# A change to a kernel

A Trainium2 kernel in raw Bass. Each change is traced through the code before it is run; then its result is given, and at the end why.

## The inputs

From the reference program:

~~~python
D_MODEL = 1024
BATCH = 1
SEQ = 256
DEPTH = 1
N_MIXERS = 2
EPS = 1e-5
CONV_WIDTH = 31
CONF_INNER = D_MODEL
SSM_EXPAND = 2
D_INNER = SSM_EXPAND * D_MODEL
SSM_HEAD_DIM = 64
SSM_HEADS = D_INNER // SSM_HEAD_DIM
SSM_GROUPS = 8
SSM_STATE = 128
SSM_CONV = 4
SSD_CHUNK = 128
SSM_CONV_DIM = D_INNER + 2 * SSM_GROUPS * SSM_STATE
SSM_IN_WIDTH = 2 * D_INNER + 2 * SSM_GROUPS * SSM_STATE + SSM_HEADS
N_EXPERTS = 32
TOP_K = 4
D_FF = D_MODEL
SWIGLU_LIMIT = 7.0
SWIGLU_ALPHA = 1.702
MOE_BLOCK = 256
kernel_name = 'hybrid_conformer_mamba2_moe_adaln'
~~~

The reference program's inputs, by name, type and shape:

~~~text
x: float32 [1, 256, 1024]
c: float32 [1, 1024]
ada_w: float32 [1, 1024, 6144]
ada_b: float32 [1, 6144]
mix_norm_g: float32 [1, 1024]
ffn_norm_g: float32 [1, 1024]
conf_pw1_w: float32 [1, 1024, 2048]
conf_pw1_b: float32 [1, 2048]
conf_dw_w: float32 [1, 31, 1024]
conf_dw_b: float32 [1, 1024]
conf_ln_g: float32 [1, 1024]
conf_ln_b: float32 [1, 1024]
conf_pw2_w: float32 [1, 1024, 1024]
conf_pw2_b: float32 [1, 1024]
ssm_in_w: float32 [0, 1024, 6176]
ssm_conv_w: float32 [0, 4, 4096]
ssm_conv_b: float32 [0, 4096]
ssm_dt_bias: float32 [0, 32]
ssm_a_log: float32 [0, 32]
ssm_d: float32 [0, 32]
ssm_norm_g: float32 [0, 2048]
ssm_out_w: float32 [0, 2048, 1024]
router_w: float32 [1, 1024, 32]
router_b: float32 [1, 32]
exp_w1: float32 [1, 32, 1024, 2048]
exp_b1: float32 [1, 32, 2048]
exp_w2: float32 [1, 32, 1024, 1024]
exp_b2: float32 [1, 32, 1024]
final_norm_g: float32 [1024]
~~~

## The kernel

This version passes the check below. Parts that the changes do not touch are left out, as marked.

~~~python
from contextlib import ExitStack
import concourse.bass as bass
from concourse import mybir
F32 = mybir.dt.float32
BF16 = mybir.dt.bfloat16
I32 = mybir.dt.int32
U32 = mybir.dt.uint32
ALU = mybir.AluOpType
ACT = mybir.ActivationFunctionType
AX = mybir.AxisListType
P = 128
EPS = 1e-5
LIMIT = 7.0
ALPHA = 1.702
TOP_K = 4
# ... lines 16 to 21 stand in the diff
PE_STEPS = 6
BLK = 32
def build_trunk(nc, x, c, ada_w, ada_b, mix_g, ffn_g, pw1_w, pw1_b, dw_w, dw_b, ln_g, ln_b,
                pw2_w, pw2_b, router_w, router_b, exp_w1, exp_b1, exp_w2, exp_b2, final_g, out):
    T, D = x.shape[1], x.shape[2]
    E = router_w.shape[2]
    F = exp_w2.shape[2]
    TAPS = dw_w.shape[1]
    PAD = TAPS - 1
    KT = D // P
    TT = T // P
    H = F // 2
# ... lines 34 to 44 left out
    with ctx:
        def sb(name, shape, dt=F32):
            return ctx.enter_context(nc.sbuf_tensor(name, shape, dt))
# ... lines 48 to 52 left out
        hT = sb("hT", [P, KT, T])
# ... lines 54 to 56 left out
        NB = P // BLK
# ... lines 58 to 60 left out
        UB = 8
# ... lines 62 to 64 left out
        hsplit = arena[:, 0:3 * TT * D // 2].bitcast(BF16).rearrange("p (t a d) -> p a t d", a=3, t=TT)
# ... lines 66 to 73 left out
        onehotT = sb("onehotT", [P, 2, TT, P])
# ... lines 75 to 85 left out
        actT = sb("actT", [P, 8, P])
# ... lines 87 to 95 left out
        ysb = sb("ysb", [P, 2, H])
# ... lines 97 to 105 left out
        b1s = sb("b1s", [3 * E, 2 * F], BF16)
        b1f = sb("b1f", [E, 2 * F])[:, :]
        b1r, b1m = flat[0:E, :], b1f.bitcast(BF16)[:, 0:2 * F]
        b2f = sb("b2f", [P, H])
        g2half = sb("g2half", [P, H])
        pw2b_row = g2half[0:64, :]
        ffng_row = sb("ffng_row", [64, H])
        g2full = sb("g2full", [P, D])
        rw = sb("rw", [P, KT, E])
        rb_row = sb("rb_row", [P, E])
        ident = sb("ident", [P, P])
        mean_of = sb("mean_of", [P, P])
        ones_bf = sb("ones_bf", [P, P], BF16)
        before = sb("before", [P, P], BF16)
# ... lines 120 to 126 stand in the diff
        topi = sb("topi", [P, TT, 8], U32)
        topf = sb("topf", [P, TT, TOP_K])
        negm = sb("negm", [P, TT])
        prob = sb("prob", [P, TT, TOP_K])
        psum4 = sb("psum4", [P, TT])
        rp4 = sb("rp4", [P, TT])
        gatek = sb("gatek", [P, TT, TOP_K])
        hits, gates4 = (flat[:, at:at + TT * TOP_K * E].rearrange("p (t k e) -> p t k e", t=TT, k=TOP_K)
                        for at in (D, D + TT * TOP_K * E))
# ... lines 136 to 138 left out
        over = sb("over", [P, E])
        wide = sb("wide", [P, E + 2], I32)
        extras = sb("extras", [P, 1], I32)
        slot = sb("slot", [P, TT, E + 2])
# ... lines 143 to 145 left out
        ranked = sb("ranked", [P, E])
# ... lines 147 to 152 left out
        over2 = sb("over2", [P, E])
        onehot_bf = sb("onehot_bf", [P, 2, TT, WIDE], BF16)
        bias_of = sb("bias_of", [3 * E, 2, WIDE], BF16)
# ... lines 156 to 164 left out
        bank = [ctx.enter_context(nc.psum_tensor(f"bank{n}", [P, 512], F32)) for n in range(8)]
        S_PS = [bank[6:8], bank[4:6]]
# ... lines 167 to 170 left out
        used = sem("chunks_used")
        s_const, s_const_v = sem("const_ready"), sem("const_v_ready")
# ... lines 173 to 196 left out
        g_clamped, sig_ready, act_ready, aT_done, aT_ready = (sem(n) for n in
            ("g_clamped", "sigmoid_ready", "act_ready", "act_turned", "actT_ready"))
        y_ready, sc_done, acc_done, u_clamped, mid_act = (sem(n) for n in
# ... lines 200 to 202 left out
        s_sum, s_ssq, s_fr, s_fin, s_ff = sem("sum_ready"), sem("sumsq_ready"), sem("final_root"), sem("final_scaled"), sem("final_rstd")
        block = ctx.enter_context(nc.Block())
        C0, MG, PB1, DB, LG, LB, AB, VECS = 0, 8, 16, 32, 40, 48, 56, 72
        def w_slot(n):
            return ring[:, n % RING, :]
# ... lines 208 to 222 stand in the diff
            return 2 if m == WIDE else P // m
        def span(m):
            return D // parts(m)
        def up_to(m, n, r):
            return bank[2 * r + n][:, :] if m == WIDE else bank[n][m * r:m * r + m, 0:span(m)]
        @block.sync
        def _(sp):
            sp.dma_start(acc[:, :, :], x[0].rearrange("(t p) d -> p t d", p=P)).then_inc(s_x, 16)
            pw1_v = pw1_w[0].rearrange("(k p) (h n) -> p h k n", p=P, h=2)
            for n, (what, k) in enumerate(stream):
                if n >= RING:
                    sp.wait_ge(used, n - RING + 1)
                dst = w_slot(n)
                if what == "ada":
                    src = ada_w[0, (k % KT) * P:(k % KT + 1) * P, k // KT * 2048:(k // KT + 1) * 2048]
                elif what == "pw1":
                    dst = dst.rearrange("p (h k n) -> p h k n", h=2, k=KT)
                    src = pw1_v[:, :, :, k * P:(k + 1) * P]
                else:
                    dst = dst.rearrange("p (a n) -> p a n", a=2)
                    two = slice(2 * k * P, (2 * k + 2) * P)
                    src = pw2_w[0, two, :].rearrange("(a p) n -> p a n", p=P)
                sp.dma_start(dst, src).then_inc(landed[n % RING], 16)
                if n == RING - 1:
# ... lines 247 to 249 left out
                    for g in range(2):
                        for j in range(4):
                            at = (g + 1) * 2 * D + j * H
                            sp.dma_start(ada_rows[g][32 * j:32 * j + 32, :],
                                         ada_b[0, at:at + H].partition_broadcast(32)).then_inc(s_ab, 16)
                    for j in range(2):
                        sp.dma_start(ffng_row[32 * j:32 * j + 32, :],
                                     ffn_g[0, j * H:(j + 1) * H].partition_broadcast(32)).then_inc(s_ab, 16)
                        sp.dma_start(pw2b_row[32 * j:32 * j + 32, :],
                                     pw2_b[0, j * H:(j + 1) * H].partition_broadcast(32)).then_inc(s_ab, 16)
                    sp.wait_ge(s_b2z, 1)
                    for r in range(2):
                        sp.dma_start(b2f[64 * r:64 * r + E, :], exp_b2[0, :, r * H:(r + 1) * H]).then_inc(s_b2, 16)
            w1_rows = exp_w1[0].rearrange("e (k p) n -> e k p n", p=P)
            w2_rows = exp_w2[0].rearrange("e (q p a) n -> e q p (a n)", p=P, a=2)
            def expert(i, e):
                for q in range(NCH):
                    sp.wait_ge(used, i * NCH + (CH_EXP + q - RING + 1))
                    if q < KT:
                        dst = w_slot(q)
                        src = w1_rows[bass.ds(e, 1), q, :, :].rearrange("e p n -> (e p) n")
                    else:
                        dst = w_slot(q)
                        src = w2_rows[bass.ds(e, 1), q - KT, :, :].rearrange("e p n -> (e p) n")
                    sp.dma_start(dst, src).then_inc(landed[q], 16)
# ... lines 275 to 289 left out
        def _(pool):
            n = [0]
            def step(ins):
                n[0] += 1
                ins.then_inc(pool_s, 1)
            pool.memset(dwrow, 0.0).then_inc(s_pad, 1)
            pool.memset(b2f[:, :], 0.0).then_inc(s_b2z, 1)
            step(pool.memset(ident[:, :], 0.0))
            step(pool.memset(before[:, :], 1.0))
            pool.wait_ge(pool_s, 2)
            pool.affine_select(out=ident[:, :], in_=ident[:, :], compare_op=ALU.not_equal, fill=1.0,
                               base=0, pattern=[[-1, P]], channel_multiplier=1).then_inc(s_const, 1)
            pool.affine_select(out=before[:, :], in_=before[:, :], compare_op=ALU.is_gt, fill=0.0,
                               base=0, pattern=[[1, P]], channel_multiplier=-1).then_inc(s_const, 1)
            pool.iota(iota_w[:, :], pattern=[[1, WIDE]], base=0, channel_multiplier=0,
                      allow_small_or_imprecise_dtypes=True).then_inc(s_const, 1)
# ... lines 306 to 311 stand in the diff
            pool.memset(ubuf, 0.0).then_inc(s_pad, 1)
            pool.memset(ushift, 0.0).then_inc(s_pad, 1)
            def spread(to, row, landing):
                for j in range(2):
                    pool.partition_broadcast(to[:, j * H:(j + 1) * H], row[32 * j:32 * j + 1, :]).then_inc(landing, 1)
# ... lines 317 to 325 left out
        def _(a):
            n = [0]
            def step(ins):
                n[0] += 1
                ins.then_inc(act_s, 1)
                return n[0]
            def row(v, at, k, landing):
                a.dma_start(vrow[at:at + k, :], v.rearrange("(r b) -> r b", b=P)).then_inc(landing, 16)
# ... lines 334 to 348 left out
            a.activation(fin[:, :], ssq[:, :], ACT.Sqrt, scale=1.0 / D, bias=eps[:, 0:1]).then_inc(s_fr0, 1)
            a.wait_ge(p_vec, 1)
            a.activation(vcol[:, :], bank[0][:, 0:VECS], ACT.Copy).then_inc(v_vec, 1)
# ... lines 352 to 358 left out
            a.wait_ge(used, number["ada", KT - 1] + 1)
            a.activation(modrow[0], bank[7][:, :], ACT.Copy).then_inc(s_row, 1)
# ... lines 361 to 374 left out
            for t in range(KT):
                a.wait_ge(used, number["pw1", t] + 1)
# ... lines 377 to 394 left out
            a.activation(b1s[0:E, :], b1f, ACT.Copy).then_inc(s_bhi, 1)
            a.wait_ge(s_brest, 1)
            a.activation(b1s[E:2 * E, :], b1r, ACT.Copy).then_inc(s_bmid, 1)
            a.activation(b1m, b1r, ACT.Copy).then_inc(s_bmid, 1)
# ... lines 399 to 408 left out
            def h2T_out(t, r, b):
# ... lines 410 to 414 left out
                a.activation(h2T[:, 4 * r:4 * r + 4, :], bank[b][:, :].rearrange("p (k s) -> p k s", k=4),
                             ACT.Copy).then_inc(s_xt, 1)
            def high(t, r):
                a.wait_ge(s_h2, 2 * t + r + 1)
                a.activation(hsplit[:, 0, t, r * H:(r + 1) * H], h2[:, t, r * H:(r + 1) * H], ACT.Copy).then_inc(s_hi, 1)
            def mid(t, r):
                a.wait_ge(s_rest, 2 * t + r + 1)
                a.activation(hsplit[:, 1, t, r * H:(r + 1) * H], h2[:, t, r * H:(r + 1) * H], ACT.Copy).then_inc(s_mid, 1)
# ... lines 423 to 437 left out
            high(1, 1)
            a.dma_start(fng, final_g.partition_broadcast(P)).then_inc(s_fng, 16)
            a.wait_ge(s_negm, TT)
            for t in range(TT):
                a.activation(prob[:, t, :], top[:, t, 0:TOP_K], ACT.Exp, bias=negm[:, t:t + 1],
# ... lines 443 to 449 stand in the diff
                else:
                    a.activation(xg[:, b, :, 0:m], bank[4][:, 0:KT * m].rearrange("p (k s) -> p k s", k=KT),
                                 ACT.Copy).then_inc(xg_ready, 1)
            def oT_out(cnt, b):
                a.wait_ge(oT_done, cnt)
# ... lines 455 to 469 stand in the diff
            def item(it, j, ws):
                i, i2 = it * UNROLL, it * (2 * UNROLL) + 2 * j
                either(a, ws[j + 1], SIZES[j], lambda m: sigmoids(i2, m))
                either(a, ws[j + 2], SIZES[1 - j], lambda m: xg_out(i + (j + 2), 1 - j, m))
                oT_out(i + (j + 2), 1 - j)
# ... lines 475 to 481 stand in the diff
            a.wait_ge(s_seq, 4)
            with a.Fori(0, E // UNROLL) as it:
                ws = widths(a, it)
                for j in range(UNROLL):
                    item(it, j, ws)
            more = a.value_load(extras[0:1, 0:1], min_val=0, max_val=EXTRA)
            with a.If(more > 0):
                with a.Fori(0, more) as i:
                    xw = a.value_load(xwide[0:1, bass.ds(i, 1)], min_val=0, max_val=1)
                    oT_out(i + (E + 2), 0)
                    either(a, xw, REST, lambda m: xg_out(i + (E + 2), 0, m))
                    either(a, xw, REST, lambda m: sigmoids(i * 2 + 2 * E, m))
                    either(a, xw, REST, lambda m: actT_out(i * 2 + 2 * E, m))
            a.activation(fin[:, 0:1], eps[:, :], ACT.Sqrt).then_inc(s_fr, 1)
            for t in range(TT):
                a.wait_ge(acc_done, more * 2 + (2 * E + 2 + t))
                a.activation(ring[:, t, 0:D], acc[:, t, :], ACT.Square, accum_out=ssq[:, t:t + 1]).then_inc(s_ssq, 1)
# ... lines 499 to 504 left out
            a.activation(acc[:, 0, :], fgain, ACT.Copy, scale=frstd[:, 0:1]).then_inc(s_fin, 1)
        @block.vector
        def _(v):
            n = [0]
            def step(ins):
                n[0] += 1
                ins.then_inc(dve, 1)
                return n[0]
            def link(ins):
                v.wait_ge(dve, step(ins))
# ... lines 515 to 520 stand in the diff
            step(v.memset(wide[:, :], 0))
            step(v.memset(seq[:, 0:1], 0))
            step(v.memset(seq[:, 1:2], 1))
            step(v.memset(seq[:, E + 1:E + 2], E + 1))
# ... lines 525 to 531 stand in the diff
            v.wait_ge(dve, n[0])
            step(v.memset(tie[:, 0:1], -float(E * E * E)))
            v.tensor_reduce(eye[:, :], ident[:, :].rearrange("p (j c) -> p c j", j=SHIFTS), AX.X, ALU.add
                            ).then_inc(s_eye, 1)
            v.wait_ge(s_cact, 1)
            v.tensor_copy(cwide[:, :, :], cact[:, :].unsqueeze(2).to_broadcast([P, KT, 32])).then_inc(s_cwide, 1)
            v.wait_ge(s_fr0, 1)
            link(v.reciprocal(frstd[:, :], fin[:, :]))
            for t in range(TT):
                v.tensor_scalar(diag[:, t, :], ident[:, :], frstd[:, t:t + 1], None, ALU.mult).then_inc(s_diag, 1)
# ... lines 542 to 551 left out
            v.tensor_tensor(modcol[:, :].rearrange("p (j q) -> p j q", j=4),
                            bank[0][:, P:P + 16].rearrange("p (q j) -> p j q", j=4),
                            vcol[:, AB:AB + 16].rearrange("p (j q) -> p j q", j=4), ALU.add).then_inc(s_mod, 1)
# ... lines 555 to 558 left out
            for k in range(KT):
                v.tensor_scalar(hT[:, k, :], normed(k), a1[:, k:k + 1], modcol[:, k:k + 1],
                                ALU.mult, ALU.add).then_inc(s_h, 1)
# ... lines 562 to 568 left out
            def tap_weights(t):
                if t >= 2:
                    v.wait_ge(p_taps, t - 1)
                at = NB * (t % 4)
                v.tensor_tensor(taps_w[:, t % 2, 0:PE_STEPS, :, :],
                                wcol[:, t // 4, 0:PE_STEPS, at:at + NB].unsqueeze(3).to_broadcast([P, PE_STEPS, NB, BLK]),
                                eye[:, :].unsqueeze(1).unsqueeze(1).to_broadcast([P, PE_STEPS, NB, BLK]),
                                ALU.mult).then_inc(s_tapw, 1)
            def gated(t):
# ... lines 578 to 580 left out
                v.scalar_tensor_tensor(out=ubuf[:, t % 2, UB:UB + T], in0=bank[1 + t % 2][:, 0:T],
                                       scalar=vcol[:, PB1 + t:PB1 + t + 1], in1=glu[:, t % 2, :],
                                       op0=ALU.add, op1=ALU.mult).then_inc(s_u, 1)
# ... lines 584 to 591 left out
            def late_taps(t):
                last = [0, 0]
                for m in range(LATE):
                    side = m % 2
                    w = dwcol[:, t, m:m + 1]
                    at = UB + PE_STEPS * SHIFTS + m - PAD
# ... lines 598 to 608 left out
            def all_taps(t):
                v.wait_ge(p_taps, t + 1)
                v.tensor_tensor(conv[:, t, :], conv[:, t, :], bank[3 + t % 2][:, 0:T], ALU.add).then_inc(s_conv, 1)
            def sums(t):
# ... lines 613 to 617 left out
                else:
                    v.wait_ge(s_stat, t)
                    v.tensor_tensor(stat[:, 0:T], stat[:, 0:T], conv[:, t, :], ALU.add)
                    v.tensor_tensor(stat[:, T:2 * T], stat[:, T:2 * T], csq[:, t % 2, :], ALU.add).then_inc(s_stat, 1)
# ... lines 622 to 635 left out
            def centre(q):
                v.tensor_tensor(conv[:, 2 * q:2 * q + 2, :], conv[:, 2 * q:2 * q + 2, :],
                                over_tiles(bank[5][:, 0:T], 2), ALU.subtract).then_inc(s_cent, 1)
            v.wait_ge(p_st, 1)
            v.wait_ge(s_m2, 1)
            v.tensor_tensor(lnvar, bank[5][:, T:2 * T], lnvar, ALU.subtract).then_inc(s_var, 1)
# ... lines 642 to 647 left out
            v.wait_ge(used, number["ada", 2 * KT - 1] + 1)
            v.tensor_tensor(modrow[0], bank[6][:, :], ada_rows[0], ALU.add).then_inc(s_row, 1)
            v.wait_ge(s_cent, 4)
            for q in range(4):
                v.tensor_tensor(conv[:, 2 * q:2 * q + 2, :], conv[:, 2 * q:2 * q + 2, :],
                                over_tiles(rstd, 2), ALU.mult).then_inc(s_nrm, 1)
            v.wait_ge(s_row, 2)
            v.wait_ge(s_nrm, 4)
            v.tensor_tensor(gbias_row, modrow[0][0:64, :], pw2b_row, ALU.mult).then_inc(s_gbias, 1)
            v.wait_ge(used, number["ada", 3 * KT - 1] + 1)
            link(v.tensor_tensor(modrow[1], bank[7][:, :], ada_rows[1], ALU.add))
            v.scalar_tensor_tensor(out=modrow[1][0:64, :], in0=modrow[1][0:64, :], scalar=1.0, in1=ffng_row[:, :],
                                   op0=ALU.add, op1=ALU.mult).then_inc(s_row, 1)
            v.wait_ge(s_bhi, 1)
            v.tensor_tensor(b1r, b1f, b1s[0:E, :], ALU.subtract).then_inc(s_brest, 1)
# ... lines 663 to 667 left out
            v.tensor_tensor(b1s[2 * E:3 * E, :], b1r, b1m, ALU.subtract).then_inc(s_b1s, 1)
# ... lines 669 to 673 left out
            v.tensor_tensor(ysb[:, 0, :], b2f[:, :], g2half[:, :], ALU.mult).then_inc(y_ready, 1)
# ... lines 675 to 678 left out
            def residual(t, r, done):
                v.wait_ge(dve, done)
                v.tensor_tensor(acc[:, t, half(r)], acc[:, t, half(r)], h2[:, t, half(r)], ALU.add).then_inc(s_x2, 1)
# ... lines 682 to 684 left out
            def base(t):
                v.wait_ge(s_sq2, 2 * t + 1)
                v.tensor_scalar(base2[:, t:t + 1], ssq2[:, t, 0:1], 1.0 / D, EPS, ALU.mult, ALU.add).then_inc(s_base, 1)
# ... lines 688 to 690 left out
            def modulated(t, r):
                v.scalar_tensor_tensor(out=h2[:, t, half(r)], in0=h2[:, t, half(r)], scalar=rstd2[:, t:t + 1],
                                       in1=sh2_row[:, half(r)], op0=ALU.mult, op1=ALU.add).then_inc(s_h2, 1)
# ... lines 694 to 698 left out
            def low(t, r):
                v.wait_ge(s_mid, 2 * t + r + 1)
                v.tensor_tensor(hsplit[:, 2, t, half(r)], h2[:, t, half(r)], hsplit[:, 1, t, half(r)],
                                ALU.subtract).then_inc(s_lov, 1)
            def logits(t):
                v.wait_ge(p_log, t + 1)
                v.tensor_tensor(logit[:, t, :], bank[7][:, t * E:(t + 1) * E], rb_row[:, :], ALU.add).then_inc(s_logit, 1)
                v.wait_ge(s_logit, t + 1)
            def choose(t):
                link(v.max(top[:, t, :], logit[:, t, :]))
                v.tensor_scalar(negm[:, t:t + 1], top[:, t, 0:1], -1.0, None, ALU.mult).then_inc(s_negm, 1)
# ... lines 710 to 737 left out
            v.wait_ge(used, CH_EXP)
# ... lines 739 to 746 left out
            v.wait_ge(p_pos, 1)
            link(v.scalar_tensor_tensor(out=slot[:, :, 1:E + 1], in0=bank[0][:, 0:TT * E].rearrange("p (t e) -> p t e", t=TT),
                                        scalar=1.0, in1=mask[:, :, :], op0=ALU.add, op1=ALU.mult))
            link(v.tensor_scalar(slot[:, :, 1:E + 1], slot[:, :, 1:E + 1], -1.0, None, ALU.add))
            counts = bank[0][:, TT * E:TT * E + E]
# ... lines 752 to 757 stand in the diff
                    v.tensor_scalar(onehot[:, b, t, :], iota, slot[:, t, bass.ds(e, 1)], None,
                                    ALU.is_equal).then_inc(sel_ready, 1)
                    v.tensor_scalar(onehot_bf[:, b, t, 0:m], iota[:, 0:m], slot[:, t, bass.ds(e, 1)], None,
                                    ALU.is_equal).then_inc(sel_ready, 1)
# ... lines 762 to 772 stand in the diff
                step(v.tensor_scalar(gatek[:, t, :], prob[:, t, :], rp4[:, t:t + 1], None, ALU.mult))
            v.wait_ge(dve, n[0])
            for t in range(TT):
                step(v.tensor_tensor(gates4[:, t, :, :], hits[:, t, :, :],
                                     gatek[:, t, :].unsqueeze(2).to_broadcast([P, TOP_K, E]), ALU.mult))
            v.wait_ge(dve, n[0])
            link(v.tensor_reduce(gate[:, :, 1:E + 1], gates4[:, :, :, :].rearrange("p t k e -> p t e k"), AX.X,
                                 ALU.add))
            for t in range(TT):
                v.tensor_copy(gate4[:, t, bass.ds(0, 2, 2), :], gate[:, t, 1:E + 1].unsqueeze(1).to_broadcast([P, 2, E])
                              ).then_inc(s_gate, 1)
            def accumulate(i2, at, t):
                v.wait_ge(sc_done, i2 + t + 1)
                for r in range(2):
                    ins = v.scalar_tensor_tensor(out=acc[:, t, r * H:(r + 1) * H], in0=S_PS[t][r][:, :],
                                                 scalar=gate[:, t, bass.ds(at, 1)],
# ... lines 789 to 796 stand in the diff
                    v.tensor_scalar(u_lim[h][:, 0:c], u_ps, LIMIT, -LIMIT, ALU.min, ALU.max).then_inc(u_clamped, 1)
# ... lines 798 to 812 stand in the diff
                    v.tensor_tensor(ysb[:, 0, :], bank[2][:, :], g2half[:, :], ALU.mult).then_inc(y_ready, 1)
            def item(it, j, ws, es):
                i2 = it * (2 * UNROLL) + 2 * j
                ch = it * (UNROLL * NCH) + (CH_EXP + NCH * j)
                def select_next(m):
                    v.wait_ge(used, ch - 4)
                    select(es[j + 2], 1 - j, m)
                either(v, ws[j + 2], SIZES[1 - j], select_next)
                for t in range(TT):
                    accumulate(i2, es[j], t)
                def middle(m):
                    v.wait_ge(used, ch + KT)
                    activations(i2, m)
                    v.wait_ge(used, ch + NCH)
                    y_out(m)
                either(v, ws[j + 1], SIZES[j], middle)
            v.wait_ge(dve, n[0])
            for r in range(E // 8):
                at = slice(8 * r, 8 * r + 8)
                link(v.max(ranked[:, at], key[:, :]))
# ... lines 833 to 843 stand in the diff
            link(v.tensor_reduce(extra_n[:, :], over[:, :], AX.X, ALU.add))
            v.tensor_copy(extras[:, :], extra_n[:, :]).then_inc(s_seq, 1)
            v.wait_ge(p_gT, 1)
            v.tensor_copy(onehotT[:, 1, :, :], bank[7][:, 0:T].rearrange("p (t c) -> p t c", t=TT)).then_inc(s_gT, 1)
            v.tensor_copy(negm[:, 0:1], eps[:, :]).then_inc(acc_done, 1)
            link(v.tensor_scalar(first[:, :], iota_e[:, :], -1.0, float(E), ALU.mult, ALU.add))
            link(v.scalar_tensor_tensor(out=first[:, :], in0=over2[:, :], scalar=2.0 * E, in1=first[:, :],
                                        op0=ALU.mult, op1=ALU.add))
            link(v.tensor_tensor(first[:, :], first[:, :], over[:, :], ALU.mult))
            link(v.max(order[:, :], first[:, :]))
            link(v.tensor_scalar(orderw[:, :], order[:, :], 2.0 * E, None, ALU.is_gt))
            v.tensor_copy(xwide[:, :], orderw[0:1, :]).then_inc(s_seq, 1)
            link(v.scalar_tensor_tensor(out=order[:, :], in0=orderw[:, :], scalar=-2.0 * E, in1=order[:, :],
                                        op0=ALU.mult, op1=ALU.add))
            v.tensor_scalar(eidx[:, :], order[0:1, :], -1.0, float(E), ALU.mult, ALU.add).then_inc(s_seq, 1)
            v.wait_ge(xg_done, 1)
            for r in range(2):
                rest_of(1, r)
            for r in range(2):
# ... lines 863 to 869 stand in the diff
            with v.Fori(0, E // UNROLL) as it:
                ws = widths(v, it)
                es = [v.value_load(seq[0:1, bass.ds(it * UNROLL + j, 1)], min_val=0, max_val=E + 1)
                      for j in range(UNROLL + 2)]
                for j in range(UNROLL):
                    item(it, j, ws, es)
            last_e = v.value_load(seq[0:1, E:E + 1], min_val=0, max_val=E + 1)
            for t in range(TT):
                accumulate(2 * E, last_e, t)
            more = v.value_load(extras[0:1, 0:1], min_val=0, max_val=EXTRA)
            with v.If(more > 0):
                with v.Fori(0, more) as i:
                    e = v.value_load(eidx[0:1, bass.ds(i, 1)], min_val=0, max_val=E - 1)
# ... lines 883 to 886 left out
                    def up_done(m):
                        v.wait_ge(used, i * NCH + (CH_EXP + E * NCH + KT))
                        activations(i * 2 + 2 * E, m)
                    def down_done(m):
                        v.wait_ge(used, i * NCH + (CH_EXP + E * NCH + NCH))
# ... lines 892 to 900 left out
                    v.wait_ge(acc_done, i * 2 + (2 * E + 5))
                    v.tensor_copy(most[:, :], eps[:, :]).then_inc(x_sel, 1)
                    v.wait_ge(x_sel, i + 1)
            with v.Else():
                v.wait_ge(acc_done, 2 * E + 3)
            v.wait_ge(s_fng, 16)
            v.tensor_tensor(fgain, acc[:, 0, :], fng, ALU.mult).then_inc(s_gain, 1)
            for t in range(TT):
                v.wait_ge(s_fr, t + 2)
                v.reciprocal(frstd[:, t:t + 1], fin[:, t:t + 1]).then_inc(s_ff, 1)
            v.wait_ge(s_ff, TT)
            v.scalar_tensor_tensor(out=acc[:, 1, :], in0=acc[:, 1, :], scalar=frstd[:, 1:2], in1=fng,
                                   op0=ALU.mult, op1=ALU.mult).then_inc(s_fin2, 1)
# ... lines 914 to 920 stand in the diff
                g, k = kk // KT, kk % KT
                n = number["ada", kk]
                pe.wait_ge(*chunk_in(n))
                for j in range(4):
                    ins = mm(bank[7 - g % 2][32 * j:32 * j + 32, :], cwide[:, k, :], w_slot(n)[:, 512 * j:512 * j + 512],
                             start=(k == 0), stop=(k == KT - 1))
                ins.then_inc(used, 1)
# ... lines 928 to 936 left out
            tr(bank[0][:, 0:VECS], vrow[0:VECS, :], ident[0:VECS, 0:VECS]).then_inc(p_vec, 1)
# ... lines 938 to 965 left out
            for t in range(KT):
# ... lines 967 to 979 left out
                ins.then_inc(used, 1)
# ... lines 981 to 988 left out
            mm(bank[5][:, :], mean_of[:, :], stat, start=True, stop=True).then_inc(p_st, 1)
# ... lines 990 to 1021 left out
            for k in range(KT):
# ... lines 1023 to 1026 left out
                if k % 2:
                    ins.then_inc(used, 1)
# ... lines 1029 to 1034 left out
            mm(pos[:, 0:E], before[:, :], mask_bf[:, 0, :], start=True, stop=True)
            mm(pos[:, E:2 * E], ones_bf[:, :], mask_bf[:, 0, :], start=True, stop=False)
            mm(pos[:, E:2 * E], before[:, :], mask_bf[:, 1, :], start=False, stop=True)
            mm(pos[:, 2 * E:3 * E], ones_bf[:, :], mask_bf[:, 0, :], start=True, stop=False)
            mm(pos[:, 2 * E:3 * E], ones_bf[:, :], mask_bf[:, 1, :], start=False, stop=True).then_inc(p_pos, 1)
            def turn_onehot(b):
                for t in range(TT):
# ... lines 1042 to 1047 stand in the diff
                        for t in range(TT):
                            ins = mm(bank[4 + k // per][:, k % per * m:(k % per + 1) * m],
                                     hsplit[:, part, t, k * P:(k + 1) * P], onehot_bf[:, b, t, 0:m],
                                     start=(part == 0 and t == 0), stop=(part == 2 and t == TT - 1))
                ins.then_inc(xg_done, 1)
            def first_gather(m):
                per = 512 // m
                for k in range(KT):
                    to = bank[4 + k // per][:, k % per * m:(k % per + 1) * m]
                    for part in range(3):
                        mm(to, hsplit[:, part, 0, k * P:(k + 1) * P], onehot_bf[:, 0, 0, 0:m], start=(part == 0), stop=False)
                    ins = mm(to, h2[:, 1, k * P:(k + 1) * P], onehot[:, 0, 1, 0:m], start=False, stop=True)
                ins.then_inc(xg_done, 1)
# ... lines 1061 to 1068 stand in the diff
                    ins.then_inc(sc_done, 1)
            def arrived(i, q):
# ... lines 1071 to 1081 stand in the diff
                        for r in range(parts(m)):
# ... lines 1083 to 1118 stand in the diff
                    up(i, b, m, range(2))
                either(pe, cur, SIZES[j], first)
                pe.wait_ge(s_seq, 1)
                after = class_at(it * UNROLL + (j + 2))
                pe.wait_ge(oT_ready, i + 1)
                pe.wait_ge(y_ready, i + 1)
# ... lines 1125 to 1131 stand in the diff
                either(pe, after, SIZES[1 - j], lambda m: gather(1 - b, m))
                turn_onehot(1 - b)
                pe.wait_ge(xg_ready, i + 2)
                either(pe, cur, SIZES[j], lambda m: down(i, i2, m))
                return after
            pe.wait_ge(s_tab, 1)
# ... lines 1138 to 1144 stand in the diff
                ins = tr(bank[7][:, t * P:(t + 1) * P], gate4[:, t, :, :].rearrange("p r e -> p (r e)"), ident[:, :])
            ins.then_inc(p_gT, 1)
            with pe.Fori(0, E // UNROLL) as it:
                prev, cur = class_at(it * UNROLL), class_at(it * UNROLL + 1)
                for j in range(UNROLL):
                    prev, cur = cur, item(it, j, prev, cur)
            pe.wait_ge(s_seq, 4)
            wl = pe.value_load(wide[0:1, E:E + 1], min_val=0, max_val=1)
            more = pe.value_load(extras[0:1, 0:1], min_val=0, max_val=EXTRA)
# ... lines 1154 to 1156 left out
            pe.wait_ge(acc_done, 2 * E + 1)
            either(pe, wl, SIZES[1], lambda m: scatter(1, m))
            with pe.If(more > 0):
                with pe.Fori(0, more) as i:
                    xw = pe.value_load(xwide[0:1, bass.ds(i, 1)], min_val=0, max_val=1)
                    pe.wait_ge(sel_ready, i * 5 + 5 * (E + 2))
                    pe.wait_ge(acc_done, i * 2 + (2 * E + 3))
# ... lines 1164 to 1192 left out
~~~

## The check

Each version is built for the chip and then run in the instruction-level simulator with its race detector on. The run must end, and the outputs must be finite and agree with the reference within bounds. A version can fail by a data race, a semaphore race, a deadlock, NaN or inf, wrong values, a read of memory that it has not written, or a refusal by the build. The simulator fills memory that was never written with NaN and refuses most reads of bytes that still belong to an earlier tile.

## Change 1, to the kernel above

~~~diff
--- before.py
+++ after.py
@@ -16,6 +16,7 @@
 SMALL = 32
 MIDDLE = 64
 WIDE = 128
+LARGE = WIDE + SMALL
 RING = 12
 UNROLL = 2
 SHIFTS = 4
@@ -120,7 +121,16 @@
         iota_s = sb("iota_s", [P, P // SMALL, SMALL])
         iota_m = sb("iota_m", [P, P // MIDDLE, MIDDLE])
         iota_w = sb("iota_w", [P, WIDE])
+        iota_r = sb("iota_r", [P, P // SMALL, SMALL])
         iota_e = sb("iota_e", [P, E])
+        room = sb("room", [P, E])
+        levels = sb("levels", [P, E])
+        late_act = sb("late_act", [P, 2 * P])
+        onehot_rbf = sb("onehot_rbf", [P, TT, SMALL], BF16)
+        hflat = hT[:, :, :].rearrange("p k s -> p (k s)")
+        onehot_r, onehotT_r, actT_r = (hflat[:, 2 * n * P:2 * n * P + 2 * P].rearrange("p (t c) -> p t c", t=2) for n in range(3))
+        xg_r = hflat[:, 6 * P:8 * P].rearrange("p (k s) -> p k s", k=KT)
+        g_lim_r, u_lim_r, ysb_r = hflat[:, 8 * P:10 * P], hflat[:, 10 * P:12 * P], hflat[:, 12 * P:16 * P]
         eps = sb("eps", [P, 1])
         logit = sb("logit", [P, TT, E])
         top = sb("top", [P, TT, 8])
@@ -208,15 +218,22 @@
         def chunk_in(n):
             return landed[n % RING], 16 * (n // RING + 1)
         def widths(eng, it):
-            return [eng.value_load(wide[0:1, bass.ds(it * UNROLL + j, 1)], min_val=0, max_val=1)
+            return [eng.value_load(wide[0:1, bass.ds(it * UNROLL + j, 1)], min_val=0, max_val=2)
                     for j in range(UNROLL + 2)]
-        SIZES = [(MIDDLE, WIDE), (SMALL, MIDDLE)]
+        SIZES = [(MIDDLE, WIDE, LARGE), (SMALL, MIDDLE)]
+        FIRST = (MIDDLE, WIDE)
         REST = (SMALL, WIDE)
         TOPS = E // 2 - 1
         THIRD = TOPS // 3
         def either(eng, is_wide, sizes, emit):
             with eng.If(is_wide > 0):
-                emit(sizes[1])
+                if len(sizes) > 2:
+                    with eng.If(is_wide > 1):
+                        emit(sizes[2])
+                    with eng.Else():
+                        emit(sizes[1])
+                else:
+                    emit(sizes[1])
             with eng.Else():
                 emit(sizes[0])
         def parts(m):
@@ -306,6 +323,8 @@
             pool.iota(iota_m[:, :, :], pattern=[[0, P // MIDDLE], [1, MIDDLE]], base=0, channel_multiplier=0,
                       allow_small_or_imprecise_dtypes=True).then_inc(s_const, 1)
             pool.iota(iota_s[:, :, :], pattern=[[0, P // SMALL], [1, SMALL]], base=0, channel_multiplier=0,
+                      allow_small_or_imprecise_dtypes=True).then_inc(s_const, 1)
+            pool.iota(iota_r[:, :, :], pattern=[[0, P // SMALL], [1, SMALL]], base=WIDE, channel_multiplier=0,
                       allow_small_or_imprecise_dtypes=True).then_inc(s_const, 1)
             pool.iota(iota_e[:, :], pattern=[[1, E]], base=0, channel_multiplier=0,
                       allow_small_or_imprecise_dtypes=True).then_inc(s_const, 1)
@@ -443,7 +462,10 @@
                              accum_out=psum4[:, t:t + 1]).then_inc(s_prob, 1)
             def xg_out(cnt, b, m):
                 a.wait_ge(xg_done, cnt)
-                if m == WIDE:
+                if m == LARGE:
+                    a.activation(xg_r, bank[7][:, 0:2 * P].rearrange("p (k s) -> p k s", k=KT), ACT.Copy)
+                    a.activation(onehotT_r, bank[7][:, 2 * P:4 * P].rearrange("p (t s) -> p t s", t=TT), ACT.Copy)
+                if m >= WIDE:
                     a.activation(xg[:, b, 0:4, :], bank[4][:, :].rearrange("p (k s) -> p k s", k=4), ACT.Copy)
                     a.activation(xg[:, b, 4:8, :], bank[5][:, :].rearrange("p (k s) -> p k s", k=4),
                                  ACT.Copy).then_inc(xg_ready, 1)
@@ -455,15 +477,19 @@
                 a.activation(onehotT[:, b, :, :], bank[6][:, 0:TT * P].rearrange("p (t s) -> p t s", t=TT),
                              ACT.Copy).then_inc(oT_ready, 1)
             def sigmoids(i2, m):
-                c = 4 * m
+                c = 4 * min(m, WIDE)
                 for h in range(2):
                     a.wait_ge(g_clamped, i2 + (h + 1))
+                    if m == LARGE and h:
+                        a.activation(late_act[:, :], g_lim_r, ACT.Sigmoid, scale=ALPHA)
                     a.activation(act[:, h * c:(h + 1) * c], g_lim[h][:, 0:c], ACT.Sigmoid,
                                  scale=ALPHA).then_inc(sig_ready, 1)
             def actT_out(i2, m):
-                q = KT * m // WIDE // 2
+                q = KT * min(m, WIDE) // WIDE // 2
                 for h in range(2):
                     a.wait_ge(aT_done, i2 + (h + 1))
+                    if m == LARGE and h:
+                        a.activation(actT_r, bank[7][:, 0:2 * P].rearrange("p (a s) -> p a s", a=2), ACT.Copy)
                     a.activation(actT[:, q * h:q * h + q, :],
                                  bank[5 - h][:, 0:q * P].rearrange("p (q s) -> p q s", q=q),
                                  ACT.Copy).then_inc(aT_ready, 1)
@@ -475,7 +501,7 @@
                 either(a, ws[j + 1], SIZES[j], lambda m: actT_out(i2, m))
             a.wait_ge(s_tab, 1)
             w0 = a.value_load(wide[0:1, 1:2], min_val=0, max_val=1)
-            either(a, w0, SIZES[0], lambda m: xg_out(1, 0, m))
+            either(a, w0, FIRST, lambda m: xg_out(1, 0, m))
             oT_out(1, 0)
             mid(1, 0)
             mid(1, 1)
@@ -515,6 +541,8 @@
             step(v.memset(ones_bf[:, :], 1.0))
             step(v.memset(mean_of[:, :], 1.0 / D))
             step(v.memset(slot[:, :, :], -1.0))
+            link(v.memset(room[:, :], float(LARGE)))
+            step(v.memset(room[:, 0:1], float(WIDE)))
             link(v.memset(gate[:, :, :], 0.0))
             step(v.memset(bsel[:, :], 0.0))
             step(v.memset(gate[:, :, 0:1], 1.0))
@@ -525,7 +553,7 @@
             v.memset(eps[:, :], EPS).then_inc(s_const_v, 1)
             v.wait_ge(dve, n[0])
             v.wait_ge(s_const_v, 1)
-            v.wait_ge(s_const, 6)
+            v.wait_ge(s_const, 7)
             for b in range(3):
                 step(v.tensor_copy(bsel[E * b:E * b + E, 1:E + 1], ident[0:E, 0:E]))
             step(v.tensor_scalar(tie[:, :], iota_e[:, :], -1.0, float(E - 1), ALU.mult, ALU.add))
@@ -752,6 +780,13 @@
             v.tensor_scalar(wide[:, 1:2], counts[:, 0:1], float(MIDDLE), None, ALU.is_gt).then_inc(s_tab, 1)
             v.wait_ge(s_tab, 1)
             def select(e, b, m):
+                if m == LARGE:
+                    m = WIDE
+                    later = iota_r[:, :, :].rearrange("p a s -> p (a s)")
+                    for t in range(TT):
+                        v.tensor_scalar(onehot_r[:, t, :], later, slot[:, t, bass.ds(e, 1)], None, ALU.is_equal)
+                        v.tensor_scalar(onehot_rbf[:, t, :], later[:, 0:SMALL], slot[:, t, bass.ds(e, 1)], None,
+                                        ALU.is_equal)
                 iota = {SMALL: iota_s[:, :, :].rearrange("p a s -> p (a s)"), WIDE: iota_w[:, :],
                         MIDDLE: iota_m[:, :, :].rearrange("p a s -> p (a s)")}[m]
                 for t in range(TT):
@@ -762,11 +797,12 @@
                 v.tensor_copy(bias_of[:, b, 0:m], bsel[:, bass.ds(e, 1)].to_broadcast([3 * E, m])
                               ).then_inc(sel_ready, 1)
             w0 = v.value_load(wide[0:1, 1:2], min_val=0, max_val=1)
-            either(v, w0, SIZES[0], lambda m: select(1, 0, m))
+            either(v, w0, FIRST, lambda m: select(1, 0, m))
             step(v.scalar_tensor_tensor(out=key[:, :], in0=counts, scalar=float(E), in1=tie[:, :],
                                         op0=ALU.mult, op1=ALU.add))
-            step(v.tensor_scalar(over[:, :], counts, float(WIDE), None, ALU.is_gt))
-            step(v.tensor_scalar(over2[:, :], counts, float(WIDE + SMALL), None, ALU.is_gt))
+            step(v.tensor_tensor(over[:, :], counts, room[:, :], ALU.is_gt))
+            step(v.scalar_tensor_tensor(out=over2[:, :], in0=counts, scalar=float(-SMALL), in1=room[:, :],
+                                        op0=ALU.add, op1=ALU.is_gt))
             v.wait_ge(s_prob, TT)
             link(v.reciprocal(rp4[:, :], psum4[:, :]))
             for t in range(TT):
@@ -789,8 +825,12 @@
                                                  in1=acc[:, t, r * H:(r + 1) * H], op0=ALU.mult, op1=ALU.add)
                 ins.then_inc(acc_done, 1)
             def activations(i2, m):
+                large, m = m == LARGE, min(m, WIDE)
                 c = 4 * m
                 for h in range(2):
+                    if large and h:
+                        v.tensor_scalar(g_lim_r, bank[7][:, 0:2 * P], LIMIT, None, ALU.min)
+                        v.tensor_scalar(u_lim_r, bank[7][:, 2 * P:4 * P], LIMIT, -LIMIT, ALU.min, ALU.max)
                     g_ps, u_ps = (bank[2 * h + n][:, :] if m == WIDE else bank[n][:, h * c:(h + 1) * c] if m == MIDDLE
                                   else bank[n][:, bass.ds(h, c, 2)] for n in range(2))
                     v.tensor_scalar(g_lim[h][:, 0:c], g_ps, LIMIT, None, ALU.min).then_inc(g_clamped, 1)
@@ -798,15 +838,21 @@
                 for h in range(2):
                     v.wait_ge(u_clamped, i2 + (h + 1))
                     v.wait_ge(g_clamped, i2 + (h + 1))
+                    if large and h:
+                        v.scalar_tensor_tensor(out=u_lim_r, in0=u_lim_r, scalar=1.0, in1=g_lim_r, op0=ALU.add, op1=ALU.mult)
                     v.scalar_tensor_tensor(out=u_lim[h][:, 0:c], in0=u_lim[h][:, 0:c], scalar=1.0,
                                            in1=g_lim[h][:, 0:c], op0=ALU.add, op1=ALU.mult).then_inc(mid_act, 1)
                 for h in range(2):
                     v.wait_ge(mid_act, i2 + (h + 1))
                     v.wait_ge(sig_ready, i2 + (h + 1))
+                    if large and h:
+                        v.tensor_tensor(late_act[:, :], late_act[:, :], u_lim_r, ALU.mult)
                     v.tensor_tensor(act[:, h * c:(h + 1) * c], act[:, h * c:(h + 1) * c], u_lim[h][:, 0:c],
                                     ALU.mult).then_inc(act_ready, 1)
             def y_out(m):
-                if m == WIDE:
+                if m == LARGE:
+                    v.tensor_tensor(ysb_r, bank[5][:, :], g2half[:, :], ALU.mult)
+                if m >= WIDE:
                     v.tensor_tensor(ysb[:, 0, :], bank[2][:, :], g2full[:, 0:H], ALU.mult)
                     v.tensor_tensor(ysb[:, 1, :], bank[3][:, :], g2full[:, H:], ALU.mult).then_inc(y_ready, 1)
                 else:
@@ -833,11 +879,17 @@
                 link(v.max_index(ranked_e[:, at], ranked[:, at], key[:, :]))
                 if r < E // 8 - 1:
                     link(v.match_replace(key[:, :], ranked[:, at], key[:, :], -float(E * E * E * E)))
+            link(v.tensor_scalar(levels[:, :], ranked[:, :], E * (MIDDLE + 1) - 0.5, None, ALU.is_gt))
+            link(v.scalar_tensor_tensor(out=levels[:, :], in0=ranked[:, :], scalar=E * (WIDE + 1) - 0.5,
+                                        in1=levels[:, :], op0=ALU.is_gt, op1=ALU.add))
             for where, ranks, most_rows in ((slice(3, E + 1, 6), slice(THIRD, 2 * THIRD), MIDDLE),
                                             (slice(5, E + 1, 6), slice(0, THIRD), MIDDLE),
                                             (slice(7, E + 1, 6), slice(2 * THIRD, TOPS), MIDDLE),
                                             (slice(2, E + 1, 2), slice(TOPS, E - 1), SMALL)):
-                step(v.tensor_scalar(wide[:, where], ranked[:, ranks], E * (most_rows + 1) - 0.5, None, ALU.is_gt))
+                if most_rows == MIDDLE:
+                    step(v.tensor_copy(wide[:, where], levels[:, ranks]))
+                else:
+                    step(v.tensor_scalar(wide[:, where], ranked[:, ranks], E * (most_rows + 1) - 0.5, None, ALU.is_gt))
                 step(v.tensor_scalar(seq[:, where], ranked_e[:, ranks], 1.0, None, ALU.add))
                 step(v.tensor_copy(nexte[0:1, slice(where.start - 1, E, where.step)], ranked_e[0:1, ranks]))
             v.tensor_copy(most[:, :], eps[:, :]).then_inc(s_seq, 1)
@@ -863,7 +915,8 @@
                 low(1, r)
             v.wait_ge(s_seq, 4)
             def prepare_extra(e):
-                step(v.tensor_scalar(slot[:, :, E + 1:E + 2], slot[:, :, bass.ds(e + 1, 1)], float(-WIDE), None, ALU.add))
+                step(v.tensor_scalar(slot[:, :, E + 1:E + 2], slot[:, :, bass.ds(e + 1, 1)], room[:, bass.ds(e, 1)], None,
+                                     ALU.subtract))
                 v.tensor_copy(bsel[:, E + 1:E + 2], bsel[:, bass.ds(e + 1, 1)]).then_inc(s_xcol, 1)
             v.wait_ge(dve, n[0])
             v.wait_ge(acc_done, 1)
@@ -914,7 +967,7 @@
         @block.tensor
         def _(pe):
             mm, tr = pe.matmul, pe.transpose
-            pe.wait_ge(s_const, 6)
+            pe.wait_ge(s_const, 7)
             pe.wait_ge(s_c, 16)
             tr(bank[1][:, 0:KT], vrow[0:KT, :], ident[0:KT, 0:KT]).then_inc(p_c, 1)
             def ada(kk):
@@ -1042,6 +1095,15 @@
                     ins = tr(bank[6][:, t * P:(t + 1) * P], onehot[:, b, t, :], ident[:, :])
                 ins.then_inc(oT_done, 1)
             def gather(b, m):
+                if m == LARGE:
+                    m = WIDE
+                    for k in range(KT):
+                        for part in range(3):
+                            for t in range(TT):
+                                mm(bank[7][:, k * SMALL:(k + 1) * SMALL], hsplit[:, part, t, k * P:(k + 1) * P],
+                                   onehot_rbf[:, t, :], start=(part == 0 and t == 0), stop=(part == 2 and t == TT - 1))
+                    for t in range(TT):
+                        tr(bank[7][:, (2 + t) * P:(3 + t) * P], onehot_r[:, t, :], ident[:, :])
                 per = 512 // m
                 for k in range(KT):
                     for part in range(3):
@@ -1061,8 +1123,11 @@
             def scatter(b, m):
                 for t in range(TT):
                     for r in range(2):
-                        if m == WIDE:
-                            ins = mm(S_PS[t][r][:, :], onehotT[:, b, t, :], ysb[:, r, :], start=True, stop=True)
+                        if m >= WIDE:
+                            ins = mm(S_PS[t][r][:, :], onehotT[:, b, t, :], ysb[:, r, :], start=True, stop=(m == WIDE))
+                            if m == LARGE:
+                                ins = mm(S_PS[t][r][:, :], onehotT_r[64 * r:64 * r + 64, t, :],
+                                         ysb_r[64 * r:64 * r + 64, :], start=False, stop=True)
                         else:
                             ins = mm(S_PS[t][r][:, :], onehotT[64 * r:64 * r + 64, b, t, :],
                                      ysb[64 * r:64 * r + 64, 0, :], start=True, stop=True)
@@ -1071,11 +1136,26 @@
                 pe.wait_ge(landed[q], i * 16 + 16 * (CH_EXP // RING + 1))
                 return w_slot(q)
             def up_bias(b, m):
+                m = min(m, WIDE)
                 for n in range(2):
                     for r in range(parts(m)):
                         at = n * F + r * span(m)
                         mm(up_to(m, n, r), bias_of[:, b, 0:m], b1s[:, at:at + span(m)], start=True, stop=False)
+            def quarter(w, r):
+                return w.rearrange("p (n f) -> p n f", n=2)[:, :, r * 2 * P:(r + 1) * 2 * P]
+            def up_later(k, wk):
+                for r in range(4):
+                    ins = mm(bank[7][SMALL * r:SMALL * r + SMALL, :], xg_r[:, k, :], quarter(wk, r),
+                             start=False, stop=(k == KT - 1))
+                return ins
             def up(i, b, m, ks):
+                large, m = m == LARGE, min(m, WIDE)
+                if large and ks[0]:
+                    for r in range(4):
+                        mm(bank[7][SMALL * r:SMALL * r + SMALL, :], bias_of[:, b, 0:SMALL], quarter(b1s[:, :], r),
+                           start=True, stop=False)
+                    for k in range(ks[0]):
+                        up_later(k, w_slot(k)).then_inc(used, 1)
                 for k in ks:
                     wk = arrived(i, k)
                     for n in range(2):
@@ -1083,36 +1163,48 @@
                             at = n * F + r * span(m)
                             ins = mm(up_to(m, n, r), xg[:, b, k, 0:m], wk[:, at:at + span(m)],
                                      start=False, stop=(k == KT - 1))
-                    ins.then_inc(used, 1)
+                    if large and ks[0]:
+                        ins = up_later(k, wk)
+                    if ks[0] or not large:
+                        ins.then_inc(used, 1)
             def down(i, i2, m):
+                large, m = m == LARGE, min(m, WIDE)
                 q = KT * m // WIDE // 2
                 for h in range(2):
                     pe.wait_ge(act_ready, i2 + (h + 1))
+                    if large and h:
+                        for a in range(2):
+                            tr(bank[7][:, a * P:(a + 1) * P], late_act[:, bass.ds(a, P, 2)], ident[:, :])
                     for n in range(q):
                         ins = tr(bank[5 - h][:, n * P:(n + 1) * P], act[:, bass.ds((h * q + n - n % 2) * P + n % 2, P, 2) if q > 1 else slice(h * P, h * P + P)],
                                  ident[:, :])
                     ins.then_inc(aT_done, 1)
-                pe.wait_ge(aT_ready, i2 + 1)
+                pe.wait_ge(aT_ready, i2 + (2 if large else 1))
                 for f in range(KT):
-                    if f == q:
+                    if f == q and not large:
                         pe.wait_ge(aT_ready, i2 + 2)
                     wk = arrived(i, KT + f // 2) if f % 2 == 0 else wk
                     at = f // (2 * q) * m
                     sides = 2 if m == SMALL else 1
                     row = m * (f % sides)
                     for r in range(2):
+                        columns = wk[:, f % 2 * D + r * H:f % 2 * D + (r + 1) * H]
                         dst = bank[2 + r][:, :] if m == WIDE else bank[2][64 * r + row:64 * r + row + m, :]
-                        ins = mm(dst, actT[:, f % (2 * q), at:at + m], wk[:, f % 2 * D + r * H:f % 2 * D + (r + 1) * H],
-                                 start=(f < sides), stop=(f >= KT - sides))
+                        ins = mm(dst, actT[:, f % (2 * q), at:at + m], columns, start=(f < sides), stop=(f >= KT - sides))
+                    if large:
+                        for r in range(2):
+                            row = 64 * r + SMALL * (f % 2)
+                            ins = mm(bank[5][row:row + SMALL, :], actT_r[:, f % 2, f // 2 * SMALL:(f // 2 + 1) * SMALL],
+                                     wk[:, f % 2 * D + r * H:f % 2 * D + (r + 1) * H], start=(f < 2), stop=(f >= KT - 2))
                     if f % 2:
                         ins.then_inc(used, 1)
             def class_at(at):
-                return pe.value_load(wide[0:1, bass.ds(at, 1)], min_val=0, max_val=1)
+                return pe.value_load(wide[0:1, bass.ds(at, 1)], min_val=0, max_val=2)
             def item(it, j, prev, cur):
                 i, i2, b = it * UNROLL, it * (2 * UNROLL) + 2 * j, j
                 i = i + j
                 def first(m):
-                    if m == WIDE:
+                    if m >= WIDE:
                         pe.wait_ge(y_ready, i + 1)
                     up_bias(b, m)
                     pe.wait_ge(xg_ready, i + 1)
@@ -1125,7 +1217,11 @@
                 pe.wait_ge(s_gT, 1)
                 pe.wait_ge(acc_done, i2 + 1)
                 either(pe, prev, SIZES[1 - j], lambda m: scatter(1 - b, m))
-                either(pe, cur, SIZES[j], lambda m: up(i, b, m, range(2, KT)))
+                def others(m):
+                    if m == LARGE:
+                        pe.wait_ge(acc_done, i2 + 2)
+                    up(i, b, m, range(2, KT))
+                either(pe, cur, SIZES[j], others)
                 pe.wait_ge(sel_ready, i * 5 + 10)
                 pe.wait_ge(acc_done, i2 + 3)
                 pe.wait_ge(s_lov, 2 * TT)
@@ -1138,7 +1234,7 @@
             w0 = pe.value_load(wide[0:1, 1:2], min_val=0, max_val=1)
             pe.wait_ge(sel_ready, 5)
             pe.wait_ge(s_lov, TT)
-            either(pe, w0, SIZES[0], first_gather)
+            either(pe, w0, FIRST, first_gather)
             turn_onehot(0)
             pe.wait_ge(s_gate, TT)
             for t in range(TT):
~~~

### Trace

**Step 1. Hunks in order.**
- Constants: LARGE = 160.
- Buffers: iota_r, room, levels, late_act, onehot_rbf. The tensor hT (8×256 = 2048 floats = 16P) is carved into onehot_r 0–2P, onehotT_r 2–4P, actT_r 4–6P, xg_r 6–8P, g_lim_r 8–10P, u_lim_r 10–12P, ysb_r 12–16P.
- widths and class_at: max 2. SIZES[0] gains LARGE; FIRST is added; either nests a second If.
- Pool: one more iota. The waits on s_const go from 6 to 7.
- Scalar: xg_out, sigmoids and actT_out read bank 7 or g_lim_r.
- Vector: room memsets, select, over/over2, activations, y_out, levels into wide, prepare_extra.
- PE: gather, scatter, up_bias, up, down, first, others, with banks 5 and 7.

**Step 2. Constants and counts.** Increments of s_const: two affine_selects, iota_w, iota_m, iota_s, iota_r, iota_e, seven in all. Both printed waits say 7. `link(v.memset(room...))` waits before `room[:, 0:1]` is overwritten, and a later `v.wait_ge(dve, n[0])` covers the second memset. iota_r holds 128..159 four times, which matches `pattern=[[0, 4],[1, 32]], base=WIDE`. New bytes per partition are 512+128+128+1024+128 = 1920; the total cannot be formed because other allocations are left out.

**Step 3. Which positions can be LARGE?** levels is 0, 1 or 2 for counts ≤64, 65..128, ≥129 (rank key 32·count + 0..31, thresholds 32·65−0.5 and 32·129−0.5). It is copied only to positions 3,9,15,21,27 / 5,11,... / 7,13,..., five each, ranks 0..14. Even positions keep 0/1. Position 1 (expert 0) gets only `wide[:, 1:2]` 0/1, so FIRST is enough, and room[0] = 128 agrees. Are the even positions ever above 64 rows? Total assignments are 256·4 = 1024, so the sixteenth largest is at most 64. In an item, ws[j+1] goes with SIZES[j] and ws[j+2] with SIZES[1−j]; for j=0 these are odd and even positions, for j=1 even and odd. Value 2 meets only SIZES[0], and `wl` at position 32 stays within 1.

**Step 4. Overflow.** `over` is counts > room, and `over2` is counts−32 > room. prepare_extra subtracts room[e], with e the zero-based expert and slot column e+1. An expert with 200 rows puts 160 in the main pass and 40 in a WIDE extra, since 168 > 160. With 190 rows, 158 > 160 fails and 30 fit SMALL. Each instruction has one PSUM input (counts, bank 0), which is legal. room is read by `room[:, bass.ds(e, 1)]`, one fp32 per partition.

**Step 5. Gather into bank 7.** A LARGE position p+1 is gathered in item p. Bank 7 is S_PS[0][1]. `pe.wait_ge(acc_done, i2 + 3)` precedes gather; the count is 1 before the loop and grows by 2 per item, so both accumulates of item p are over. Each k group (six matmuls on 32 columns) finishes before the next start=True clears bits of the bank, so no open group is lost. Columns 0–255 hold the rows and 256–511 the two transposes. onehot_r and onehot_rbf are written before the sel_ready increments on the same in-order Vector queue; PE waits `sel_ready, i * 5 + 10`. Scalar copies bank 7 out before its xg_ready increment, and PE waits `xg_ready, i + 2` before down, while turn_onehot only uses bank 6. The next scatter into bank 7 is later still.

**Step 6. Single-buffered pieces.** Could a second LARGE overwrite onehotT_r early? Position p+1 is scattered in item p+2, and position p+3 is gathered in that same item after scatter on the PE queue. Scalar overwrites only after xg_done from that gather, and the Trainium skill states that matmuls complete in program order. xg_r is last read in item p+1's up. ysb_r is rewritten by y_out in p+3 after waiting on used beyond that scatter. onehot_r is rewritten by select in item p+2 after `used >= ch - 4`, which item p+1's ups supply, long past item p's gather.

**Step 7. Up, and the moved increments.** First part, ks = 0,1: the WIDE matmuls run and `used` is not incremented. In others: wait acc_done i2+2, meaning 1+i2 plus the t=0 accumulate of this item, whose last read is bank 7. Bias opens four quadrants, then up_later(0) and (1) each increment, then six more increments: eight in all. Vector's `used, ch + KT` is met exactly. Does anything need the first two increments before scatter? The loader for the next expert's q=0 needs used = i·12+CH_EXP+1, which comes later without being needed by item i. Vector's select_next needs ch−4, supplied by the preceding item; accumulate needs scatter, which PE issued before others. No cycle. Slot 0 is overwritten only after up_later(0)'s own increment.

**Step 8. Shapes.** quarter gives [P, 2, 256], 512 fp32 moving elements, the single-bank limit. The output is a [32, 512] slice with start partitions 0,32,64,96, legal column tiles. A 3-D moving operand beside a 2-D output holds equal counts; the printed lines do not show the builder's check. Columns 0–255 are gate and 256–511 are up, as activations reads them.

**Step 9. Activations.** At h=1 Vector writes g_lim_r and u_lim_r before g_clamped and u_clamped reach i2+2. The second loop waits for both before u_lim_r is updated; the third waits mid_act i2+2 and sig_ready i2+2 before late_act is multiplied. Sigmoid reads g_lim_r after g_clamped i2+2. All same-engine chains have a wait on a later instruction of the in-order queue.

**Step 10. Down.** PE waits act_ready i2+2 before transposing late_act into bank 7, whose Vector reads are then done. Column a::2 of quarter r gives hidden index 256r+2p+a, matching w2's "(q p a)" packing: actT_r[:, f%2, 32·(f//2)...] against chunk KT+f//2, half f%2. Bank 5 held the h=0 transposes; `aT_ready, i2 + 2` comes before any write there. Quadrant 64r+32(f%2) starts at f<2 and stops at f≥6, a disjoint group each. Vector reads bank 5 in y_out after used ch+NCH; the next item's first part writes banks 0/1 for SMALL or MIDDLE, and waits y_ready before scatter.

**Step 11. Scatter.** The first matmul opens with start=True, K=128; the second adds K=64 rows at 64r. ysb_r rows 64r..64r+63 hold half r, two partial sums, scaled by g2half laid out by halves, and the repeated one-hot rows add the partials. A row-tile collision needs disjoint row groups in flight; K=128 covers every group, so it conflicts with the second.

**Step 12. The hT alias.** The printed writer that names hT is `v.tensor_scalar(hT[:, k, :]...)`, before the mixer. Could another view such as fng or fgain live there? Those definitions are left out, so no overlap is shown. The first LARGE select is at position 3, after the router.

**Step 13. Weighing.** No fault was followed to the end. The riskiest new access is bank 7 shared by scatter and the late rows; `pe.wait_ge(acc_done, i2 + 2)` closes it. What remains is unseen: hidden aliases of hT, SBUF space, and the 3-D moving operand. The forecast is that the version will pass.

Verdict before the run: it passes the check (chance of passing: 77 in 100).

### Result

The version passed the check. It also gave the right result on a Trainium2 chip.

## Why change 1 passed

A near version failed with a data race:

~~~text
PsumBankConflict: PSUM bank conflict (core 0): DVE READ(bank0) and the earlier PE WRITE(bank0) both use PSUM bank 0, partitions 0-31, and nothing orders them: the earlier instruction is PE instruction #1289 and engine DVE is only synchronized with PE instructions through #1280.
Prior Instruction I-3554 :  PE Matmult wait:S[landed0]>=R[PE_tmp_3551] out=[dt.float32@bank0_set:[[512, 32], [1, 256]]] in=[dt.float32@ring_set:[[24576, 128], [1, 256]], dt.float32@xg_set+1024:[[2048, 128], [1, 32]]] start_tensor_calc=False stop_tensor_calc=False tile_size=(128, 32) tile_position=(0, 0) 
[cut]
~~~

From that version to this one:

~~~diff
--- before.py
+++ after.py
@@ -852,5 +852,5 @@
             def y_out(m):
                 if m == LARGE:
-                    v.tensor_tensor(ysb_r, bank[0][:, :], g2half[:, :], ALU.mult)
+                    v.tensor_tensor(ysb_r, bank[5][:, :], g2half[:, :], ALU.mult)
                 if m >= WIDE:
                     v.tensor_tensor(ysb[:, 0, :], bank[2][:, :], g2full[:, 0:H], ALU.mult)
@@ -1195,5 +1195,5 @@
                         for r in range(2):
                             row = 64 * r + SMALL * (f % 2)
-                            ins = mm(bank[0][row:row + SMALL, :], actT_r[:, f % 2, f // 2 * SMALL:(f // 2 + 1) * SMALL],
+                            ins = mm(bank[5][row:row + SMALL, :], actT_r[:, f % 2, f // 2 * SMALL:(f // 2 + 1) * SMALL],
                                      wk[:, f % 2 * D + r * H:f % 2 * D + (r + 1) * H], start=(f < 2), stop=(f >= KT - 2))
                     if f % 2:
~~~

The place most easily broken is the PSUM bank holding the late rows' down product until Vector reads it in `y_out`. The next item's `first` waits on `y_ready` only `if m >= WIDE`. A LARGE item has j=0, so its successor is SMALL or MIDDLE, skips that wait, and `up_bias` and `up` write banks 0 and 1 at once.

The near version kept the product in `bank[0]`. Its message names a PE write on bank 0, partitions 0-31, 256 columns, reading xg at +1024: b=1, k=0, the next SMALL item's first up matmul. With eight bias matmuls ahead of it, it is the ninth, which fits #1289 against a synchronized #1280. The printed part does not name the DVE read, but the two versions differ in only one Vector line, the `bank[0][:, :]` read in `y_out`, and with that read moved the race is gone.

In `bank[5]` the next writer is the following item's scatter (`S_PS[1]` is banks 4 and 5), and `pe.wait_ge(y_ready, i + 1)` stands before it. On the other side, `pe.wait_ge(aT_ready, i2 + (2 if large else 1))` lets Scalar finish copying the h=0 transposes out of bank 5 first. The deciding rule is the PSUM page's: two engines must not touch one bank and quadrant together unordered. The code supplies the order.

The trace in hindsight. Step 10 decided it: it placed the next item's first writes in banks 0/1 and the `y_ready` wait before scatter. Step 13 ranked bank 7 above this bank.

Steps 5 and 6 do not say how they number items. Their statements hold together when item p is the one that works on position p: it gathers p+1 and scatters p-1.

The code's `i` is one less than that p, since the item with index i works on position i+1 and `class_at(it * UNROLL + (j + 2))` reads position i+2 for its gather. A reader who takes p for `i` finds every item number in the two steps one too high, with the order unchanged.

Step 11's row-group argument is a guess. Step 12 rested on left-out definitions. Both runs passing leaves the hT aliases and 3-D moving operand of steps 8 and 12 without a fault on the tested input.

To carry over. When a change parks a matmul result in an existing PSUM bank, find the next writer of that bank for every size class and check that a wait on the reader's semaphore precedes it, including classes whose wait is conditional.
